# A change to a kernel

A Trainium2 kernel in raw Bass. Each change is traced through the code before it is run; then its result is given, and at the end why.

## The inputs

From the reference program:

~~~python
D_MODEL = 1024
BATCH = 1
SEQ = 256
DEPTH = 2
N_MIXERS = 2
HEAD_DIM = 128
GDN_HEADS = D_MODEL // HEAD_DIM
GDN_CONV = 4
GDN_CHUNK = 64
NSA_Q_HEADS = D_MODEL // HEAD_DIM
NSA_KV_HEADS = NSA_Q_HEADS // 4
CMP_LEN = 32
CMP_STRIDE = 16
SLC_BLOCK = 64
SLC_TOPK = 16
WINDOW = 512
NSA_Q_BLOCK = 64
MEM_TOKENS = 256
MEM_HEADS = 4
NUM_BUCKETS = 32
MAX_DISTANCE = 128
D_FF = ((8 * D_MODEL // 3 + 255) // 256) * 256
FFN_CONV = 3
MEM_WIDTH = MEM_HEADS * HEAD_DIM
MIX_WIDTH = D_MODEL + MEM_WIDTH
GDN_COLS = 4 * GDN_HEADS * HEAD_DIM + 2 * GDN_HEADS
NSA_KV_WIDTH = NSA_KV_HEADS * HEAD_DIM
NSA_COLS = NSA_Q_HEADS * HEAD_DIM + 6 * NSA_KV_WIDTH + 3 * NSA_Q_HEADS
N_GDN = (DEPTH + 1) // 2
N_NSA = DEPTH // 2
EPS = 1e-6
GRID_W = 64
CTX_LEN = 256
HEAD_DIM_2 = 64
ATTN_WIDTH = D_MODEL // 2
N_Q_HEADS = ATTN_WIDTH // HEAD_DIM_2
N_KV_HEADS = 2
Q_GROUP = N_Q_HEADS // N_KV_HEADS
KV_WIDTH = N_KV_HEADS * HEAD_DIM_2
ATTN_SCALE = HEAD_DIM_2 ** -0.5
Q_BLOCK = 128
N_MOD = 9
def setup_inputs(seed=0):
    out = dict(first_inputs(seed))
    for name, value in second_inputs(seed + 1).items():
        if name != "x":
            out[name + "_2"] = value
    return out
def setup_inputs(seed=0):
    import zlib
    import numpy as np
    out = dict(_drawn_inputs(seed))
    spreads = {}
    factors = {'norm_mix_w': 3.047,
     'norm_ffn_w': 2.767,
     'mem_norm_w': 8.0,
     'gdn_norm_w': 4.857,
     'nsa_cmp_pos_k': 8.0,
     'nsa_cmp_pos_v': 10.825,
     'ffn_conv_b': 4.04,
     'ctx_2': 5.216,
     'b_mod_2': 3.765,
     'qk_norm_g_2': 8.0,
     'pool_scale_2': 5.241,
     'v_norm_g_2': 5.536,
     'b_sp_2': 5.444,
     'rel_bias': 2.908}
    for name, (base, spread) in spreads.items():
        noise = np.random.default_rng([zlib.crc32(name.encode()), seed]).standard_normal(out[name].shape)
        drawn = base * np.exp(spread * noise) if base else spread * noise
        out[name] = __import__('jax').numpy.asarray(drawn.astype(out[name].dtype))
    for name, factor in factors.items():
        out[name] = (out[name] * factor).astype(out[name].dtype)
    return out
~~~

## The kernel

This version passes the check below. Parts that the changes do not touch are left out, as marked.

~~~python
import math
import numpy as np
import concourse.bass as bass
from concourse import mybir
F32 = mybir.dt.float32
F32R = mybir.dt.float32r
BF16 = mybir.dt.bfloat16
ALU = mybir.AluOpType
ACT = mybir.ActivationFunctionType
AX_X = mybir.AxisListType.X
P = 128
S = 256
D = 1024
DK = D // P
TT2 = S // P
NH = 8
C = 64
F = 2816
FB = F // P
MEMH = 4
NCMP = (S - 32) // 16 + 1
NMOD = 9 * DK
EPS = 1e-6
SCALE = P ** -0.5
NEG = -1e30
RAW = 3
PAIRS = 2
R = 6
MODS = 4
TILES = 16
BUCKETS = 32
def columns(parts):
    at, out = 0, {}
    for name, width in parts:
        out[name] = (at, at + width)
        at += width
    return out, at
VEC, NVEC = columns([
# ... lines 39 to 42 left out
SMALL, NSMALL = columns([
    ("w_ba", DK * 16), ("w_gate", DK * 24), ("w2_k", P), ("w2_v", P), ("pool_w", 4 * P)])
CST, NCST = columns([
# ... lines 46 to 48 left out
STREAM = [("mem_kv0", 4), ("gdn_in", 18), ("out0", 6), ("ffn0", 33),
# ... lines 50 to 52 left out
NSLOT = sum(n for _, n in STREAM)
class Queue:
    def __init__(self, engine, sem, apart=None):
        self.engine, self.sem, self.n, self.i = engine, sem, 0, None
        self.seen, self.apart = {}, apart
    def wait(self, *ticks):
        for sem, value in ticks:
            if isinstance(value, int):
                if self.seen.get(sem.name, 0) >= value:
                    continue
                self.seen[sem.name] = value
            self.engine.wait_ge(sem, value)
    def done(self, instruction):
        instruction.then_inc(self.sem, 1)
        if self.i is None:
            self.n += 1
            return (self.sem, self.n)
        self.k += 1
        return (self.sem, self.i * self.per + (self.n + self.k))
    def run(self, op, *args, after=(), **kw):
        self.wait(*after)
        if self.apart is not None and self.i is not None:
            self.engine.sem_inc(self.apart, 1)
        return self.done(op(*args, **kw))
    def last(self):
        return (self.sem, self.n)
    def enter(self, i, per):
        self.i, self.per, self.k = i, per, 0
    def leave(self, times):
        assert self.k == self.per
        self.n += times * self.per
        self.i = None
class Ring:
    def __init__(self, raw, high, low, arrived, rounded, split, used):
        self.raw, self.high, self.low = raw, high, low
        self.arrived, self.rounded, self.split_, self.used = arrived, rounded, split, used
        self.g = 0
    def slot(self, i, u):
        at = self.g + u
        high, low = (x[:, at % PAIRS, :].rearrange("p (t c) -> p t c", c=P) for x in (self.high, self.low))
        return (high, low), (self.split_, i * R + (at + 1)), (self.used, i * R + (at + 1))
    def split(self, V, A, i, u, halves=(0, 1)):
# ... lines 95 to 109 left out
def program(nc, src, weights, y_out, scratch):
    def sbuf(name, shape, dt=F32):
        return nc.alloc_sbuf_tensor(name, [P] + shape, dt)
    V = Queue(nc.vector, nc.alloc_semaphore("vector_done"))
    A = Queue(nc.scalar, nc.alloc_semaphore("scalar_done"), apart=nc.alloc_semaphore("apart"))
    T = Queue(nc.tensor, nc.alloc_semaphore("tensor_done"))
    L = Queue(nc.gpsimd, nc.alloc_semaphore("gpsimd_done"))
    ring = Ring(sbuf("raw", [RAW, TILES * P]), sbuf("high", [PAIRS, TILES * P], F32R),
                sbuf("low", [PAIRS, TILES * P], F32R), [nc.alloc_semaphore(f"arrived{r}") for r in range(RAW)],
                nc.alloc_semaphore("halves_rounded"), nc.alloc_semaphore("slots_split"),
                nc.alloc_semaphore("slots_used"))
    ve, ac, te = nc.vector, nc.scalar, nc.tensor
    X = sbuf("X", [DK, S])
    SIDE = sbuf("SIDE", [DK, S])
    at_proj = nc.sbuf_base
    PROJ = sbuf("PROJ", [36, S])
    MIX = sbuf("MIX", [12, S])
    KV = sbuf("KV", [DK, S])
    at_areas = nc.sbuf_base
    AR = [sbuf(f"AR{n}", [2048]) for n in range(5)]
    STATE = sbuf("STATE", [NH, P])
    VNEW = sbuf("VNEW", [NH, P])
# ... lines 132 to 134 left out
    rows = sbuf("rows", [16])
    tab = sbuf("tab", [NH])
    onehot = sbuf("onehot", [512])
    RINV = sbuf("RINV", [S])
    RINV2 = sbuf("RINV2", [S])
    zeros = sbuf("zeros", [512], BF16)
    epsc = sbuf("epsc", [4])
# ... lines 142 to 146 left out
    XH, XL = (nc.alloc_sbuf_tensor_at(name, [P, 12, S], F32R, offset=at_areas + n * 12 * S * 4)
              for n, name in enumerate(("XH", "XL")))
    HIDH, HIDL = (nc.alloc_sbuf_tensor_at(name, [P, 4, S], F32R, offset=at_proj + n * 4 * S * 4)
                  for n, name in enumerate(("HIDH", "HIDL")))
    BH, BL = (nc.alloc_sbuf_tensor_at(name, [P, 2, 960], F32R, offset=at_areas + n * 2 * 1024 * 4)
              for n, name in enumerate(("BH", "BL")))
    MRING = nc.alloc_sbuf_tensor_at("MRING", [P, MODS, D], F32, offset=at_proj + 8 * S * 4)
    ACC = nc.alloc_psum_tensor("ACC", [P, 4, 512], F32)
    WRK = nc.alloc_psum_tensor("WRK", [P, 4, 512], F32)
    def v_(name, k=0, n=None):
        a, b = VEC[name]
        return vec[:, a + k:(a + k + n if n else b)]
    def s_(name):
        return small[:, SMALL[name][0]:SMALL[name][1]]
    def c_(name):
        return cst[:, CST[name][0]:CST[name][1]]
    ident, ones = c_("ident"), c_("ones")
    def heads(ap, h=NH):
        return ap.rearrange("p (h i) -> p h i", h=h)
    def over_rows(ap, h=NH):
        return ap.unsqueeze(1).broadcast_to([ap.shape[0], h, ap.shape[1]])
    def over_cols(ap, n=P):
        return ap.unsqueeze(2).broadcast_to([ap.shape[0], ap.shape[1], n])
    def flat(ps, a, b):
        return ps[:, a:b, :].rearrange("p b c -> p (b c)")
    def everything():
        return [V.last(), A.last(), T.last(), (ring.used, ring.g)]
    loaded = {}
    def load(name, dst, source):
        loaded[name] = (nc.alloc_semaphore("load_" + name), 16)
        nc.sync.dma_start(dst, source).then_inc(loaded[name][0], 16)
    def fill(n):
        nc.sync.dma_start(ring.raw[:, n % RAW, :], weights[n % NSLOT, :, :]).then_inc(ring.arrived[n % RAW], 16)
# ... lines 180 to 191 left out
    def stream_from(n0, n1):
        full = (n1 - n0) // R
        with nc.sync.Fori(0, full) as i:
            for u in range(R):
                nc.sync.wait_ge(ring.split_, i * R + (n0 + u - RAW + 1))
                nc.sync.dma_start(ring.raw[:, (n0 + u) % RAW, :],
                                  weights[bass.ds(i * R + (n0 + u), 1), :, :].rearrange("a p n -> p (a n)")
                                  ).then_inc(ring.arrived[(n0 + u) % RAW], 16)
        for n in range(n0 + full * R, n1):
            nc.sync.wait_ge(ring.split_, n - RAW + 1)
            fill(n)
# ... lines 203 to 209 left out
    for q in (V, A, T):
        q.wait(made, loaded["vec"], loaded["first_cst"])
    def mm(out, lhsT, rhs, start=True, stop=True, **kw):
        return te.matmul(out, lhsT, rhs, start=start, stop=stop, **kw)
    def mm3(out, parts, tile, xh, xl, start, stop, **kw):
        high, low = parts
        mm(out, high[:, tile, :], xh, start, False, **kw)
        mm(out, high[:, tile, :], xl, False, False, **kw)
        return mm(out, low[:, tile, :], xh, False, stop, **kw)
    def next_split(i, u):
        at = ring.g + u + PAIRS
        if isinstance(i, int) and u == held[0]:
            owed.extend([0, 1])
        elif not isinstance(i, int) or at <= NSLOT:
            ring.split(V, A, i, u + PAIRS)
    held = [None]
    owed = []
    def later_split():
        if ring.g + PAIRS - 1 <= NSLOT:
            owed.extend([0, 1])
    def owed_split(n):
        for half in owed[:n]:
            ring.split(V, A, 0, PAIRS - 1, (half,))
        del owed[:n]
    def root_table():
        A.run(ac.activation, epsc[:, 2:3], epsc[:, 3:4], ACT.Sqrt)
    def squares(source, after, blocks=None):
        sq = AR[4][:, :].rearrange("p (k t) -> p k t", t=S)
        A.wait(*after)
        V.wait(*after)
        ticks = []
        for k in range(DK):
            t = A.run(ac.activation, sq[:, k, :], source[:, k, :], ACT.Square, after=[blocks[k]] if blocks else ())
            if k % 2:
                ticks.append(V.run(ve.tensor_tensor, sq[:, k, :], sq[:, k - 1, :], sq[:, k, :], ALU.add, after=[t]))
        return ticks
    def root_of_sums(dst, pairs):
        sums = WRK[:, 3, 0:S]
        for n, t in enumerate(pairs):
            T.wait(t)
            last = mm(sums, ones, AR[4][:, (2 * n + 1) * S:(2 * n + 2) * S], n == 0, n == len(pairs) - 1)
        t = T.done(last)
        owed_split(1)
        return A.run(ac.activation, dst, sums, ACT.Sqrt, scale=1.0 / D, bias=epsc[:, 0:1], after=[t])
    def root_mean_square(dst, pairs):
        return V.run(ve.reciprocal, dst, dst, after=[root_of_sums(dst, pairs)])
    def rms_norm(dst, source, gain, after, shift=None, parts=True, blocks=None):
        T.wait(*after)
        t = root_mean_square(RINV[:, :], squares(source, after, blocks))
        ready = normed(dst, source, gain, RINV, t, shift, parts)
        owed_split(1)
        return ready
    def low_part(k, dst, shift, t):
        return V.run(ve.scalar_tensor_tensor, XL[:, k, :], dst[:, k, :],
                     0.0 if shift is None else shift[:, k:k + 1], XH[:, k, :].bitcast(F32),
                     ALU.add, ALU.subtract, after=[t])
    def high_part(k, dst, shift, t):
        if shift is None:
            return A.run(ac.activation, XH[:, k, :], dst[:, k, :], ACT.Copy, after=[t])
        return A.run(ac.activation, XH[:, k, :], dst[:, k, :], ACT.Identity, bias=shift[:, k:k + 1], after=[t])
    def normed(dst, source, gain, rinv, t, shift=None, parts=True):
        ready = []
# ... lines 272 to 283 left out
    def project_two(n, evacuate, ready, source, gain, blocks, shift=None):
# ... lines 285 to 287 left out
        def norm():
            root = root_of_sums(RINV2[:, :], pairs)
            def rest():
                t = V.run(ve.reciprocal, RINV2[:, :], RINV2[:, :], after=[root])
                ticks.extend(normed(dst, source, gain, RINV2, t, parts=False))
            return rest
# ... lines 294 to 300 left out
        ready = [low_part(k, dst, shift, highs[k]) for k in range(DK)]
        owed_split(2)
        T.wait(free)
        return ready
    def head_norm(blocks, half, divisor, factor, after):
        n = 4 * len(blocks)
        sq = [AR[p // 2][:, (p % 2) * 1024:(p % 2 + 1) * 1024].rearrange("p (k t) -> p k t", t=S) for p in range(4)]
        sel = AR[3][0:16, :].rearrange("p (h c) -> p h c", c=C if half else P)
        made = V.run(ve.tensor_copy, sel[:, 0:16, :], over_cols(ident[0:16, 0:16], C if half else P), after=after)
        sums = WRK[0:16, 3, 0:S]
        T.wait(*after)
        for p, piece in enumerate(blocks):
            t = A.run(ac.activation, sq[p], piece, ACT.Square, after=after)
            T.wait(t)
            for k in range(4):
                b = 4 * p + k
                pick = c_("pick_half")[:, 14 - 2 * b:30 - 2 * b] if half else c_("pick")[:, 15 - b:31 - b]
                last = mm(sums, pick, sq[p][:, k, :], b == 0, b == n - 1)
        r = RINV[0:16, :]
        t = A.run(ac.activation, r, sums, ACT.Sqrt, scale=1.0 / divisor, bias=epsc[0:16, 0:1], after=[T.done(last)])
        t = V.run(ve.reciprocal, r, r, after=[t, made])
        T.wait(t)
        sel = AR[3][0:16, :].rearrange("p (b c) -> p b c", c=P)
        for p, piece in enumerate(blocks):
            space = (ACC if p < 2 else WRK)[:, 2 * (p % 2):2 * (p % 2) + 2, :]
            for k in range(4):
                last = mm(space[:, k // 2, (k % 2) * S:(k % 2 + 1) * S], sel[:, 4 * p + k, :], r)
            t = T.done(last)
            V.wait(t)
            factor(p, piece, space.rearrange("p b (k t) -> p (b k) t", t=S))
        return V.last()
    def steps(n, body, per):
# ... lines 333 to 343 left out
        ring.g += n
    def project(n, evacuate, reader, per, ready=(), banks=(), beside={}):
        base, c = reader.n, per[reader]
        def body(i, u):
            parts, made, used = ring.slot(i, u)
            bank = u % 3
            if isinstance(i, int) and u < 3:
                T.wait(*banks[u:u + 1])
            else:
                T.wait((reader.sem, i * (R * c) + (base + c * (u - 2))))
            T.wait(made)
            for b in range(2):
                for k in range(DK):
                    if u == 0 and b == 0:
                        T.wait(*ready[k:k + 1])
                    last = mm3(WRK[:, bank, b * S:(b + 1) * S], parts, b * DK + k, XH[:, k, :], XL[:, k, :],
                               k == 0, k == DK - 1)
            last.then_inc(used[0], 1)
            rest = beside[u]() if isinstance(i, int) and u in beside else None
            evacuate(i, u, WRK[:, bank, :].rearrange("p (b t) -> p b t", b=2), used)
            if rest is not None:
                rest()
        steps(n, body, per)
        return [(reader.sem, max(base + c * max(m + 1, 0), 0)) for m in range(n - 3, n)] if n % 3 == 0 else None
    def to_proj(dst, off=0):
        def evacuate(i, u, bank, ready):
            next_split(i, u)
            A.run(ac.activation, dst[:, bass.ds(i * (2 * R) + (2 * u + off), 2), :], bank, ACT.Copy, after=[ready])
        return evacuate
    def open_sums(after):
        T.wait(*after)
        for b in range(4):
            mm(ACC[:, b, :], zeros[:, 0:P], zeros[:, :], skip_group_check=True)
    def add_down(parts, source):
        for kk in range(2):
            for m in range(DK):
                last = mm3(ACC[:, m // 2, (m % 2) * S:(m % 2 + 1) * S], parts, kk * DK + m, *source(kk),
                           False, True, skip_group_check=True)
        return last
    def last_down(parts, source, used):
        ticks = []
        for m in range(DK):
            for kk in range(2):
                last = mm3(ACC[:, m // 2, (m % 2) * S:(m % 2 + 1) * S], parts, kk * DK + m, *source(kk),
                           False, True, skip_group_check=True)
            if m % 2 and m < DK - 1:
                ticks.append(T.done(last))
        last.then_inc(used[0], 1)
        return ticks + [used]
# ... lines 393 to 413 left out
    def add_sums(dst, ready, gate=None):
        for m in range(DK):
            V.wait(ready[m // 2])
            s = ACC[:, m // 2, (m % 2) * S:(m % 2 + 1) * S]
            if gate is None:
                V.run(ve.tensor_tensor, dst[:, m, :], s, dst[:, m, :], ALU.add)
            else:
                V.run(ve.scalar_tensor_tensor, dst[:, m, :], s, gate[:, m:m + 1], dst[:, m, :], ALU.mult, ALU.add)
        return [(V.sem, V.n - DK + 1 + m) for m in range(DK)]
    def feed_forward(conv, after, vectors=(), ready=(), beside=None, early=None):
        hid = AR[3][:, 0:4 * S].rearrange("p (j t) -> p j t", t=S)
        V.wait(*after)
# ... lines 426 to 431 left out
        def up(i, j, u):
# ... lines 433 to 449 left out
            else:
# ... lines 451 to 453 left out
                if j:
                    parts_of(i, j - 1, t)
                def col(tap):
                    at = VEC["ffn_conv"][0] + (conv * 3 + tap) * FB if tap < 3 else VEC["ffn_bias"][0] + conv * FB
                    return vec[:, bass.ds(i * 4 + (at + j), 1)]
# ... lines 459 to 463 left out
        def silu(i, j):
            out = hid[:, j % 4, :]
            return A.run(ac.activation, out, out, ACT.Silu, after=[(V.sem, i * (4 * cv) + (base_v + cv * j + 2))])
        def by_value(j, t):
            out = hid[:, j % 4, :]
            return V.run(ve.tensor_tensor, out, out, WRK[:, j % 4, S:2 * S], ALU.mult, after=[t])
        def parts_of(i, j, t):
            out = hid[:, j % 4, :]
            if not isinstance(i, int) or i or j >= 4:
                A.wait((ring.used, i * R + (base_u + 3 * ((j - 4) // 2) + 5)))
            t = A.run(ac.activation, HIDH[:, j % 4, :], out, ACT.Copy, after=[t])
            V.run(ve.tensor_tensor, HIDL[:, j % 4, :], out, HIDH[:, j % 4, :].bitcast(F32), ALU.subtract, after=[t])
        def down(i, p, u):
            parts, made, used = ring.slot(i, u)
            T.wait(made, (V.sem, i * (4 * cv) + (base_v + cv * (2 * p + 2))))
            add_down(parts, lambda kk: (HIDH[:, (2 * p + kk) % 4, :], HIDL[:, (2 * p + kk) % 4, :])
                     ).then_inc(used[0], 1)
            next_split(i, u)
# ... lines 482 to 503 left out
        if vectors:
            modulation_rest(vectors, trips)
        if beside is not None:
            beside()
        if conv is not None or not beside:
            root_table()
        parts, made, used = ring.slot(0, 0)
        T.wait(made, (V.sem, base_v + cv * FB))
        ticks = last_down(parts, lambda kk: (HIDH[:, (FB - 2 + kk) % 4, :], HIDL[:, (FB - 2 + kk) % 4, :]), used)
        ring.g += 1
        later_split()
        if beside is not None:
            owed_split(2)
        return ticks
    mod_used = nc.alloc_semaphore("mod_blocks_used")
    mod_arrived = [nc.alloc_semaphore(f"mod_arrived{r}") for r in range(MODS)]
    taken = [0]
    COND = {"c": VNEW[:, :, :].rearrange("p h d -> p (h d)"), "c_ctx": STATE[:, :, :].rearrange("p h d -> p (h d)")}
    def modulation_loads(vectors, trips, after):
        each, first, rest = vectors[0:3]
        n, g = each * trips + rest, taken[0]
        G = Queue(nc.gpsimd, None)
        G.wait(*after)
        def fetch(i, u):
            if not isinstance(i, int) or g + u >= MODS:
                nc.gpsimd.wait_ge(mod_used, i * MODS + (g + u - MODS + 1))
            nc.gpsimd.dma_start(MRING[:, (g + u) % MODS, :],
                                src["wmod"][bass.ds(i * MODS + (first + u), 1), :, :].rearrange("a p k -> p (a k)")
                                ).then_inc(mod_arrived[(g + u) % MODS], 16)
# ... lines 533 to 538 left out
    def modulation_block(vectors, i, per_trip, u):
        what, dst = vectors[3:5]
        g = taken[0] + u
        V.wait((mod_arrived[g % MODS], i * (16 * per_trip // MODS) + 16 * (g // MODS + 1)))
        at = vectors[1] + u
        ve.scalar_tensor_tensor(MRING[:, g % MODS, :], MRING[:, g % MODS, :], 1.0, COND[what], ALU.mult, ALU.mult,
                                accum_out=dst[:, bass.ds(i * per_trip + at, 1)]).then_inc(mod_used, 1)
    def modulation_products(vectors, i, quarter):
        each = vectors[0]
        assert each % MODS == 0
        for b in range(each // 4):
            modulation_block(vectors, i, each, quarter * (each // 4) + b)
    def modulation_rest(vectors, trips):
        each, _, rest = vectors[0:3]
        for u in range(rest):
            modulation_block(vectors, 0, 0, each * trips + u)
        taken[0] += each * trips + rest
    def attend(units):
        copied, weighted = [], []
        for n in range(len(units) + 2):
# ... lines 559 to 564 left out
            if 1 <= n <= len(units):
# ... lines 566 to 568 left out
                tot = u["stats"][:, count:2 * count]
                t = V.run(ve.reciprocal, tot, tot, after=[weighted[n - 1]])
                if u["gate"] is not None:
                    t = V.run(ve.tensor_tensor, tot, tot, u["gate"], ALU.mult, after=[t])
# ... lines 573 to 575 left out
                for h in range(count):
                    for kt in range(kts):
                        at = h * kts + kt
                        last = te.transpose(space[:, at // 4, (at % 4) * P:(at % 4 + 1) * P],
                                            prob[:, h, kt * P:(kt + 1) * P], ident)
                copied.append(A.run(ac.activation, u["turned"],
                                    flat(space, 0, count * kts // 4).rearrange("p (h k q) -> p h k q", h=count, k=kts),
                                    ACT.Copy, after=[T.done(last)]))
            if n < len(units):
                u = units[n]
                view, prob = u["view"], u["prob"]
                count = view.shape[1]
                mx, tot = u["stats"][:, 0:count], u["stats"][:, count:2 * count]
                t = V.run(ve.tensor_reduce, mx, view, AX_X, ALU.max, after=[scored])
                t = V.run(ve.tensor_scalar, mx, mx, -u["scale"], None, ALU.mult, after=[t])
                for h in range(count):
                    t = A.run(ac.activation, prob[:, h, :], view[:, h, :], ACT.Exp, bias=mx[:, h:h + 1],
                              scale=u["scale"], accum_out=tot[:, h:h + 1], after=[t])
                weighted.append(t)
    def memory_units(qm):
        vtok = MIX[:, 8:12, :].rearrange("p b t -> p (b t)").rearrange("p (m h d) -> p m h d", m=TT2, h=MEMH)
        PT = AR[1][:, :].rearrange("p (h m q) -> p h m q", h=MEMH, m=TT2)
        def unit(a):
            space = WRK[:, 2 * a:2 * a + 2, :]
            def scores():
                for h in range(MEMH):
                    last = mm(space[:, h // 2, (h % 2) * S:(h % 2 + 1) * S], qm[h][:, a * P:(a + 1) * P], KV[:, h, :])
                return T.done(last)
            def values():
                T.wait(V.last())
                for h in range(MEMH):
                    for m in range(TT2):
                        last = mm(ACC[:, h // 2, (h % 2) * S:(h % 2 + 1) * S], vtok[:, m, h, :], PT[:, h, m, :],
                                  m == 0, m == TT2 - 1)
                A.run(ac.activation, MIX[:, 8:12, :], flat(ACC, 0, 2).rearrange("p (h q) -> p h q", h=MEMH), ACT.Copy,
                      after=[T.done(last)])
            return dict(scores=scores, space=space, view=flat(space, 0, 2).rearrange("p (h k) -> p h k", h=MEMH),
                        prob=heads(AR[0][:, a * 1024:(a + 1) * 1024], MEMH), stats=tiny[:, 288 + 16 * a:304 + 16 * a],
                        scale=SCALE, gate=None, turned=PT[:, :, :, a * P:(a + 1) * P], values=values if a else None)
        return [unit(a) for a in range(TT2)]
    def memory_input(layer, after):
        mem_n = AR[3][:, :].rearrange("p (k t) -> p k t", t=S)
        return rms_norm(mem_n, SIDE, v_("mem_norm", layer * DK, DK), after)
    def memory_keys(layer, ready, blocks):
        return project_two(4, to_proj(KV), ready, X, v_("norm_mix", layer * DK, DK), blocks)
    def memory_values():
        T.wait(A.last(), V.last())
        for m in range(TT2):
            for h in range(MEMH):
                last = te.transpose(ACC[:, m, h * P:(h + 1) * P], KV[:, MEMH + h, m * P:(m + 1) * P], ident)
        t = A.run(ac.activation, MIX[:, 8:12, :].rearrange("p b t -> p (b t)"), flat(ACC, 0, 2), ACT.Copy,
                  after=[T.done(last)])
        V.wait(t)
        T.wait(t)
    def gated_delta_mixer(ready):
        for q in (V, A, T):
            q.wait(loaded["cst"])
        H = AR[3][:, :].rearrange("p (k t) -> p k t", t=S)
        def conv_silu(i, u, bank, ready):
            next_split(i, u)
            block = i * (2 * R) + 2 * u
            A.run(ac.activation, before(block), before(block), ACT.Silu, after=[(V.sem, i * (6 * R) + (base + 6 * u))])
            def tap(b, j):
                return vec[:, bass.ds(block + (b + VEC["gdn_conv"][0] + j * 3 * NH), 1)]
            def out(b, j=3):
                return PROJ[:, bass.ds(block + (b + 2), 1), 3 - j:S].rearrange("p a t -> p (a t)")
            for b in range(2):
                t = A.run(ac.activation, out(b), bank[:, b, :], ACT.Copy, scale=tap(b, 3), after=[ready])
            for b in range(2):
                for j in range(3):
                    t = V.run(ve.scalar_tensor_tensor, out(b, j), bank[:, b, 0:S - 3 + j], tap(b, j), out(b, j),
                              ALU.mult, ALU.add, after=[t])
        def before(block):
            return PROJ[:, bass.ds(block, 2), :]
        base = V.n
        banks = project(12, conv_silu, V, {V: 6, A: 3}, ready=ready)
        A.run(ac.activation, PROJ[:, 24:26, :], PROJ[:, 24:26, :], ACT.Silu, after=[V.last()])
        def z_and_queries(i, u, bank, ready):
            next_split(i, u)
            at = (26 + 2 * u) % 36
            A.run(ac.activation, PROJ[:, at:at + 2, :], bank, ACT.Copy, after=[ready])
        project(6, z_and_queries, A, {A: 1}, banks=banks)
        memory_values()
        T.wait(loaded["small"])
        ba = tiny[:, 0:32].rearrange("p (t c) -> p t c", t=2)
        wba = s_("w_ba").rearrange("p (k c) -> p k c", c=16)
        for a in range(TT2):
            for k in range(DK):
                last = mm(WRK[:, 3, a * 16:(a + 1) * 16], H[:, k, a * P:(a + 1) * P], wba[:, k, :], k == 0, k == DK - 1)
        V.run(ve.tensor_copy, tiny[:, 0:32], WRK[:, 3, 0:32], after=[T.done(last)])
        q, k, v, z = (PROJ[:, 8 * n + 2:8 * n + 10, :] for n in range(4))
        ev = everything()
        qk = [PROJ[:, 4 * n + 2:4 * n + 6, :] for n in range(4)]
        ev = [head_norm(qk, False, 1, lambda n, piece, spread: V.run(
            ve.scalar_tensor_tensor, piece, spread, SCALE if n < 2 else 1.0, piece, ALU.mult, ALU.mult), ev)]
        beta = tiny[:, 32:48].rearrange("p (t h) -> p t h", t=2)
        g = tiny[:, 48:64].rearrange("p (t h) -> p t h", t=2)
        w0 = tiny[:, 64:80].rearrange("p (t h) -> p t h", t=2)
        w1 = tiny[:, 80:96].rearrange("p (t h) -> p t h", t=2)
        V.wait(loaded["rows"])
        A.wait(loaded["rows"])
        t = A.run(ac.activation, beta, ba[:, :, 0:8], ACT.Exp, scale=-1.0, after=ev)
        t = V.run(ve.tensor_scalar, beta, beta, 1.0, None, ALU.add, after=[t])
        t = V.run(ve.reciprocal, beta, beta, after=[t])
        t = V.run(ve.tensor_tensor, w0, ba[:, :, 8:16], over_rows(rows[:, 8:16], 2), ALU.add, after=[t])
        ta = A.run(ac.activation, w1, w0, ACT.Abs, after=[t])
        ta = A.run(ac.activation, w1, w1, ACT.Exp, scale=-1.0, after=[ta])
        ta = A.run(ac.activation, w1, w1, ACT.Ln, bias=epsc[:, 1:2], after=[ta])
        ea = A.run(ac.activation, rows[:, 0:8], rows[:, 0:8], ACT.Exp)
        t = V.run(ve.scalar_tensor_tensor, g, w0, 0.0, w1, ALU.max, ALU.add, after=[ta])
        t = V.run(ve.scalar_tensor_tensor, g, g, -1.0, over_rows(rows[:, 0:8], 2), ALU.mult, ALU.mult, after=[t, ea])
        T.wait(t)
        for a in range(TT2):
            mm(WRK[:, 0, a * 8:a * 8 + 8], c_("tri"), g[:, a, :])
            last = mm(WRK[:, 0, 16 + a * 8:24 + a * 8], c_("half"), g[:, a, :])
        gc = tiny[:, 96:112].rearrange("p (t h) -> p t h", t=2)
        gtot = tiny[:, 112:128].rearrange("p (t h) -> p t h", t=2)
        t = V.run(ve.tensor_copy, tiny[:, 96:128], WRK[:, 0, 0:32], after=[T.done(last)])
        bg = tiny[:, 128:144].rearrange("p (t h) -> p t h", t=2)
        kg = tiny[:, 144:160].rearrange("p (t h) -> p t h", t=2)
        ta = A.run(ac.activation, bg, gc, ACT.Exp, after=[t])
        V.run(ve.tensor_tensor, bg, bg, beta, ALU.mult, after=[ta])
        t = V.run(ve.tensor_tensor, kg, gtot, gc, ALU.subtract)
        small_done = A.run(ac.activation, kg, kg, ACT.Exp, after=[t])
        EA, EG, LT = AR[1], AR[2], AR[3]
        fre = everything()
        eg_done = []
        for a in range(TT2):
            work = heads(AR[0][:, a * 1024:(a + 1) * 1024])
            E = heads(EA[:, a * 1024:(a + 1) * 1024])
            G = heads(EG[:, a * 1024:(a + 1) * 1024])
            L = heads(LT[:, a * 1024:(a + 1) * 1024])
            tok = slice(a * P, (a + 1) * P)
            t = V.run(ve.tensor_tensor, work, over_rows(c_("tri")), over_cols(g[:, a, :]), ALU.mult, after=fre)
            T.wait(t, *fre)
            for b in range(2):
                last = mm(ACC[:, b, :], ones, AR[0][:, a * 1024 + b * 512:a * 1024 + (b + 1) * 512])
            t = T.done(last)
            gsum = flat(ACC, 0, 2).rearrange("p (h i) -> p h i", h=NH)
            te_ = A.run(ac.activation, G, gsum, ACT.Exp, after=[t])
            t = V.run(ve.tensor_tensor, E, gsum, over_cols(gc[:, a, :]), ALU.subtract, after=[te_])
            t = V.run(ve.tensor_tensor, E, E, over_rows(c_("neg")), ALU.add, after=[t])
            decayed = A.run(ac.activation, E, E, ACT.Exp, after=[t])
            t = V.run(ve.tensor_tensor, work, over_rows(ident), over_cols(beta[:, a, :]), ALU.mult, after=[t])
            T.wait(t)
            for b in range(2):
                mm(ACC[:, 2 + b, :], c_("before"), AR[0][:, a * 1024 + b * 512:a * 1024 + (b + 1) * 512])
            for h in range(NH):
                mm(WRK[:, h // 4, (h % 4) * P:(h % 4 + 1) * P], k[:, h, tok], k[:, h, tok])
            for h in range(NH):
                last = mm(WRK[:, 2 + h // 4, (h % 4) * P:(h % 4 + 1) * P], k[:, h, tok], q[:, h, tok])
            t = T.done(last)
            t = V.run(ve.tensor_tensor, L, flat(ACC, 2, 4).rearrange("p (h i) -> p h i", h=NH), E, ALU.mult, after=[t, decayed])
            V.run(ve.tensor_tensor, L, flat(WRK, 0, 2).rearrange("p (h i) -> p h i", h=NH), L, ALU.mult, after=[t])
            t = V.run(ve.tensor_tensor, E, flat(WRK, 2, 4).rearrange("p (h i) -> p h i", h=NH), E, ALU.mult)
            fre = [t, te_]
        AT = EA
        gl = tiny[:, 160:192].rearrange("p (n h) -> p n h", n=4)
        for a in range(TT2):
            G = heads(EG[:, a * 1024:(a + 1) * 1024])
            for r in range(2):
                V.run(ve.tensor_copy, gl[:, 2 * a + r, :], G[:, :, r * C + C - 1], after=fre)
            V.run(ve.tensor_tensor, q[:, :, a * P:(a + 1) * P], q[:, :, a * P:(a + 1) * P], G, ALU.mult, after=fre)
        TI, TTr, PM = AR[2], AR[4], AR[0]
        t = V.last()
        for a in range(TT2):
            V.run(ve.tensor_copy, heads(TI[:, a * 1024:(a + 1) * 1024]), over_rows(ident), after=[t])
            V.run(ve.tensor_copy, heads(TTr[:, a * 1024:(a + 1) * 1024]), over_rows(ident))
        T.wait(V.last())
        base = V.n
# ... lines 746 to 778 left out
        KB, KD, VB = AR[3], AR[2], AR[0]
        U = v.rearrange("p b t -> p (b t)")
        WT = k.rearrange("p b t -> p (b t)")
        done = V.last()
        T.wait(done)
        for a in range(TT2):
# ... lines 785 to 796 left out
            V.run(ve.tensor_tensor, heads(KD[:, cols]), kt, over_cols(kg[:, a, :]), ALU.mult, after=[small_done])
            V.run(ve.tensor_tensor, heads(VB[:, cols]), vt, over_cols(beta[:, a, :]), ALU.mult)
        T.wait(V.last())
        moved = []
        for a in range(TT2):
# ... lines 802 to 809 left out
            V.run(ve.tensor_copy, U[:, cols], flat(bank, 0, 2), after=[t])
            A.run(ac.activation, WT[:, cols], flat(bank, 2, 4), ACT.Copy, after=[t])
        qm = [PROJ[:, b, :] for b in (34, 35, 0, 1)]
        space, PT = WRK[:, 2:4, :], AR[3][:, :].rearrange("p (h m q) -> p h m q", h=MEMH, m=TT2)
        scores = flat(space, 0, 2).rearrange("p (h k) -> p h k", h=MEMH)
        memory = {}
        def memory_piece(a, piece):
            prob = heads(AR[0][:, a * 1024:(a + 1) * 1024], MEMH)
            mx, tot = tiny[:, 288 + 16 * a:292 + 16 * a], tiny[:, 292 + 16 * a:296 + 16 * a]
            if piece == 0:
                T.wait(*([memory["copied"]] if a else ()))
                for h in range(MEMH):
                    last = mm(scores[:, h, :], qm[h][:, a * P:(a + 1) * P], KV[:, h, :])
                memory["scored"] = T.done(last)
            elif piece == 1:
                t = V.run(ve.tensor_reduce, mx, scores, AX_X, ALU.max, after=[memory["scored"]])
                t = V.run(ve.tensor_scalar, mx, mx, -SCALE, None, ALU.mult, after=[t])
                for h in range(MEMH):
                    memory["exp"] = A.run(ac.activation, prob[:, h, :], scores[:, h, :], ACT.Exp, bias=mx[:, h:h + 1],
                                          scale=SCALE, accum_out=tot[:, h:h + 1], after=[t])
            elif piece == 2:
                t = V.run(ve.reciprocal, tot, tot, after=[memory["exp"]])
                memory["prob"] = V.run(ve.tensor_tensor, prob, prob, over_cols(tot, S), ALU.mult, after=[t])
            elif piece == 3:
                T.wait(memory["prob"])
                for h in range(MEMH):
# ... lines 836 to 839 left out
            else:
                memory["copied"] = A.run(ac.activation, PT[:, :, :, a * P:(a + 1) * P],
                                         flat(space, 0, 2).rearrange("p (h m q) -> p h m q", h=MEMH, m=TT2), ACT.Copy,
                                         after=[memory["turned"]])
        ready = [V.last(), A.last()]
        T.wait(*ready)
        state = STATE[:, :, :].rearrange("p h d -> p (h d)")
        for n in range(S // C):
# ... lines 848 to 864 left out
            for h in range(NH):
                last = mm(ACC[:, 2 + n % 2, h * C:(h + 1) * C], VNEW[rows_, h, :], AT[rows_, at[h]],
                          False, True, skip_group_check=True)
            out_t = T.done(last)
            if n < S // C - 1:
# ... lines 870 to 873 left out
                s1 = V.run(ve.tensor_tensor, STATE[:, :, :], STATE[:, :, :], over_cols(gl[:, n, :]), ALU.mult, after=[out_t])
                t = V.run(ve.tensor_tensor, state, flat(ACC, 0, 2), state, ALU.add, after=[t, s1])
            else:
                memory_piece(a, 3)
            ob = A.run(ac.activation, MIX[:, 0:8, n * C:(n + 1) * C], heads(ACC[:, 2 + n % 2, :]), ACT.Copy, after=[out_t])
            memory_piece(a, 4 if r else 1)
            T.wait(t, ob)
# ... lines 881 to 888 left out
        ev = everything()
# ... lines 890 to 893 left out
        V.run(ve.tensor_tensor, o, o, z, ALU.mult, after=[t, tz])
    def bias_table():
        T.wait(loaded["tab"], loaded["onehot"])
        last = mm(WRK[0:NH, 3, :], tab[0:BUCKETS + 1, :], onehot[0:BUCKETS + 1, :])
        t = A.run(ac.activation, tiny[0:NH, :], WRK[0:NH, 3, :], ACT.Copy, after=[T.done(last), V.last()])
        T.wait(t)
        put = nc.alloc_semaphore("bias_line_stored")
        loaded["table"] = (nc.alloc_semaphore("bias_table_loaded"), 16)
# ... lines 902 to 905 left out
        nc.gpsimd.dma_start(PROJ[:, 24:36, :].rearrange("p b t -> p (b t)").rearrange("p (h y) -> p h y", h=NH), over
                            ).then_inc(loaded["table"][0], 16)
    def sparse_mixer(ready):
        H = AR[3][:, :].rearrange("p (k t) -> p k t", t=S)
        table = PROJ[:, 24:36, :].rearrange("p b t -> p (b t)").rearrange("p (h y) -> p h y", h=NH)
        project(12, to_proj(PROJ), A, {A: 1}, ready=ready)
        memory_values()
        A.wait(loaded["table"])
        q, kvp, qm = PROJ[:, 0:8, :], PROJ[:, 8:20, :], [PROJ[:, 20 + h, :] for h in range(MEMH)]
        ev = everything()
# ... lines 916 to 940 left out
        for n in range(2):
            for s in range(2):
                u = 2 * n + s
                parts, made, used = ring.slot(0, u)
                T.wait(made, windows[n], *ev)
                for l in range(16):
                    at = slice((s * 16 + l) * 30, (s * 16 + l) * 30 + 30)
# ... lines 948 to 971 left out
        vt_done = A.run(ac.activation, AR[2][:, 0:1024], flat(WRK, 0, 2), ACT.Copy, after=[T.done(last)])
        T.wait(loaded["table"], qs)
        flip = c_("flip")
        PCT = MIX[:, 0:8, :]
# ... lines 976 to 1017 left out
            def scores():
                y0 = P * (1 - a)
                for b in range(2):
                    mm(sc[:, 2 * b:2 * b + 2, :], flip, table[:, g * 4 + 2 * b:g * 4 + 2 * b + 2, y0:y0 + nk],
                       skip_group_check=True)
                for h in range(4):
                    last = mm(sc[:, h, :], q[:, g * 4 + h, a * P:(a + 1) * P], kvp[:, kblock, 0:nk], False, True,
                              skip_group_check=True)
                return T.done(last)
            def values():
                for h in range(4):
                    mm(out[:, g * 4 + h, :], vtok[:, 0, j, :], PTs[:, h, 0, :], False, True, skip_group_check=True)
                    last = mm(out[:, g * 4 + h, P:S], vtok[:, 1, j, :], PTs[:, h, 1, P:S], False, True,
                              skip_group_check=True)
                if j >= 2:
                    V.run(ve.tensor_copy, MIX[:, 4 * g:4 * g + 4, :], out[:, 4 * g:4 * g + 4, :], after=[T.done(last)])
# ... lines 1034 to 1037 left out
    def modulation_of(layer, part, which):
        if which == "c_ctx":
            return modc[:, part * DK:(part + 1) * DK]
        return mods[:, layer * NMOD + part * DK:layer * NMOD + (part + 1) * DK]
    def add_bias(dst, first, n):
        V.run(ve.tensor_tensor, dst, dst, v_("b_mod", first, n), ALU.add, after=[(mod_used, taken[0])])
    def input_gain(layer, n, which, after=()):
        V.run(ve.scalar_tensor_tensor, gainA[:, :], modulation_of(layer, 3 * n + 1, which), 1.0,
              v_("norm_g", (layer * 3 + n) * DK, DK), ALU.add, ALU.mult, after=[V.last()] + list(after))
        return gainA
    def modulated(source, layer, n, which, blocks):
        dst = AR[3][:, :].rearrange("p (k t) -> p k t", t=S)
        ev = everything() if blocks is None else []
        input_gain(layer, n, which, ev)
        return rms_norm(dst, source, gainA, ev, modulation_of(layer, 3 * n, which), blocks=blocks)
    def half_ffn(stream, layer, n, which, blocks=None, vectors=(), ready=None, beside=None, early=None):
        free = everything()
        gate = tiny[:, 320:328]
        V.run(ve.tensor_scalar, gate, modulation_of(layer, 3 * n + 2, which), 0.5, None, ALU.mult, after=[V.last()])
        if ready is None:
            ready = modulated(stream, layer, n, which, blocks)
        return add_sums(stream, feed_forward(None, free, vectors, ready, beside, early), gate)
    def attention_and_pool(ready, blocks):
        KK = PROJ[:, 4:8, :].rearrange("p b t -> p (b t)").rearrange("p (g t) -> p g t", g=2)
        VT = PROJ[:, 8:10, :].rearrange("p b t -> p (b t)")
# ... lines 1063 to 1081 left out
        ready = project_two(2, keys_values(0), ready, X, gain, blocks, modulation_of(0, 3, "c"))
# ... lines 1083 to 1099 left out
        ev = everything()
# ... lines 1101 to 1103 left out
        L.run(nc.gpsimd.memset, pa, 0.0, after=ev)
# ... lines 1105 to 1116 left out
        ev = [head_norm([PROJ[:, 0:4, :], PROJ[:, 4:8, :]], True, C, lambda n, piece, spread: V.run(
            ve.scalar_tensor_tensor, piece, spread, v_("qk_norm", n, 1), piece, ALU.mult, ALU.mult), ev)]
        T.wait(*ev)
        for b in range(4):
            mm(WRK[:, b // 2, (b % 2) * S:(b % 2 + 1) * S], c_("rope"), PROJ[:, b, :])
# ... lines 1122 to 1131 left out
        ev = everything()
        T.wait(*ev)
        for kt in range(4):
            last = te.transpose(WRK[:, 3, kt * P:(kt + 1) * P], VT[:, kt * P:(kt + 1) * P], ident)
# ... lines 1136 to 1139 left out
        def unit(g, a):
            space = ACC if a == 0 else WRK
            def scores():
                for h in range(4):
                    part = slice(((g * 4 + h) % 2) * C, ((g * 4 + h) % 2 + 1) * C)
                    last = mm(space[:, h, :], PROJ[part, (g * 4 + h) // 2, a * P:(a + 1) * P], KK[part, g, :])
                return T.done(last)
            def values():
                for h in range(4):
                    part = slice(((g * 4 + h) % 2) * C, ((g * 4 + h) % 2 + 1) * C)
                    for kt in range(4):
                        last = mm(WRK[part, h // 2, 0:S], vtok[:, kt, g * C:(g + 1) * C], PTs[:, h, kt, :],
                                  kt == 0, kt == 3)
                T.wait(A.run(ac.activation, MIX[:, 2 * g:2 * g + 2, :], WRK[:, 0:2, 0:S], ACT.Copy, after=[T.done(last)]))
            return dict(scores=scores, space=space, view=space[:, :, :], prob=heads(AR[0 if a == 0 else 3][:, :], 4),
                        stats=tiny[:, 336 + 8 * a:344 + 8 * a], scale=C ** -0.5, gate=None,
# ... lines 1156 to 1165 left out
    def gmlp(blocks):
        T.wait(*modulated(X, 1, 1, "c", blocks))
        def gelu(i, u, bank, ready):
            next_split(i, u)
            A.run(ac.activation, PROJ[:, bass.ds(i * (2 * R) + 2 * u, 2), :], bank, ACT.Gelu_apprx_tanh, after=[ready])
        project(8, gelu, A, {A: 1})
        u, v = PROJ[:, 0:8, :], PROJ[:, 8:16, :]
        VN = AR[3][:, :].rearrange("p (k t) -> p k t", t=S)
# ... lines 1174 to 1179 left out
        t = A.run(ac.activation, AR[1][:, :], flat(ACC, 0, 4), ACT.Copy, after=[T.done(last), V.last()])
        T.wait(t, loaded["bsp"], loaded["w_sp"])
        wsp = KV[:, 0:4, :].rearrange("p b t -> p (b t)").rearrange("p (g q) -> p g q", g=NH)
        for a in range(TT2):
# ... lines 1184 to 1193 left out
    H = AR[3][:, :].rearrange("p (k t) -> p k t", t=S)
    G = nc.gpsimd
# ... lines 1196 to 1198 left out
    ready = normed(H, SIDE, v_("mem_norm", 0, DK), RINV, t)
    ring.split(V, A, 0, 1)
    for q_ in (A, V):
        q_.wait(loaded["x"])
    gated_delta_mixer(memory_keys(0, ready, None))
    G.wait_ge(V.sem, V.n)
    G.wait_ge(T.sem, T.n)
    for name in ("c", "c_ctx"):
        loaded[name] = (nc.alloc_semaphore("load_" + name), 16)
        G.dma_start(COND[name], src[name].partition_broadcast(P)).then_inc(loaded[name][0], 16)
    blocks = add_sums(X, out_projection(6, everything()))
    free = everything()
    ready = rms_norm(H, X, v_("norm_ffn", 0, DK), [], blocks=blocks)
# ... lines 1212 to 1215 left out
    def memory_norm():
        bias_table()
        inputs.append(memory_input(1, [(ring.used, ring.g)]))
    blocks = add_sums(X, feed_forward(0, free, (8, 0, 0, "c_ctx", modc), ready, memory_norm))
    sparse_mixer(memory_keys(1, inputs[-1], blocks))
    load_side = nc.alloc_semaphore("in_context")
# ... lines 1222 to 1224 left out
    loaded["w_sp"] = (nc.alloc_semaphore("load_w_sp"), 16)
    nc.scalar.wait_ge(A.sem, A.n)
    nc.scalar.dma_start(KV[:, 0:4, :], src["w_sp"].rearrange("p (k t) -> p k t", t=S)).then_inc(loaded["w_sp"][0], 16)
    blocks = add_sums(X, out_projection(6, everything()))
    free = everything()
    ready = rms_norm(H, X, v_("norm_ffn", DK, DK), [], blocks=blocks)
    def context_norm():
        add_bias(modc[:, :], 0, 5 * DK)
        add_bias(mods[:, 0:5 * DK], 0, 5 * DK)
        V.wait(V.last(), (ring.used, ring.g))
        A.wait(V.last(), (ring.used, ring.g), (load_side, 16))
        inputs.append(modulated(SIDE, 0, 0, "c_ctx", [V.last()] * DK))
    blocks = add_sums(X, feed_forward(1, free, (8, 0, 0, "c", mods), ready, context_norm))
    def final_norm():
        V.wait(rms_norm(X, X, v_("final_norm"), [], parts=False, blocks=blocks)[-1])
    ready = []
    def tokens_norm():
        for q_ in (V, A):
            q_.wait((ring.used, ring.g))
        ready.extend(modulated(X, 0, 0, "c", [V.last()] * DK))
    half_ffn(SIDE, 0, 0, "c_ctx", vectors=(8, 40, 0, "c", mods), ready=inputs[-1], beside=tokens_norm, early=final_norm)
    def context_input():
        add_bias(mods[:, 5 * DK:15 * DK], 5 * DK, 10 * DK)
        for q_ in (V, A):
            q_.wait((ring.used, ring.g), V.last())
        inputs.append(modulated(SIDE, 0, 1, "c_ctx", [V.last()] * DK))
# ... lines 1251 to 1255 left out
    loaded["bsp"] = (nc.alloc_semaphore("load_bsp"), 16)
    G.dma_start(VNEW[0:1, :, :].rearrange("p h d -> p (h d)"), src["bsp"].unsqueeze(0)).then_inc(loaded["bsp"][0], 16)
    V.wait(V.last())
    blocks = half_ffn(X, 1, 0, "c", blocks)
# ... lines 1260 to 1262 left out
    stored = nc.alloc_semaphore("out_stored")
# ... lines 1264 to 1313 left out
def fm(x):
    x = np.asarray(x)
    return x.reshape(-1, P).T
def in_slots(w):
    n = w.shape[1] // 256
    return w.reshape(DK, P, n, 2, P).transpose(2, 1, 3, 0, 4).reshape(n, P, TILES * P)
def up_slots(w):
    return w.reshape(DK, P, 2, FB, P).transpose(3, 1, 2, 0, 4).reshape(FB, P, TILES * P)
def down_slots(w):
    return w.reshape(-1, 2, P, D).transpose(0, 2, 1, 3).reshape(-1, P, TILES * P)
def ffn_slots(up, down):
    u, d = up_slots(up), down_slots(down)
    order = [u[0:2]]
    for p in range(1, FB // 2):
        order += [u[2 * p:2 * p + 2], d[p - 1:p]]
    return np.concatenate(order + [d[FB // 2 - 1:]])
def kernel(**inputs):
# ... lines 1331 to 1354 left out
    parts.update(ffn2c=ff[0, 0], ffn2=ff[0, 0], ffn3=ff[0, 1], ffn4=ff[1, 0], ffn5=ff[1, 1])
# ... lines 1356 to 1382 left out
    aps = {k: nc.dram_tensor("in_" + k, a.shape, F32, kind="ExternalInput").ap() for k, a in arrays.items()}
    y = nc.dram_tensor("y", (P, DK, S), F32, kind="ExternalOutput").ap()
    scratch = nc.dram_tensor("bias_line", (NH, 512), F32, kind="Internal").ap()
# ... lines 1386 to 1389 left out
~~~

## The check

Each version is built for the chip and then run in the instruction-level simulator with its race detector on. The run must end, and the outputs must be finite and agree with the reference within bounds. A version can fail by a data race, a semaphore race, a deadlock, NaN or inf, wrong values, a read of memory that it has not written, or a refusal by the build. The simulator fills memory that was never written with NaN and refuses most reads of bytes that still belong to an earlier tile. The race detector takes semaphore waits and drains, with what follows from them, as order. Queue order serves between TensorE's matmuls and transposes, except in the row-tile case below; on another engine it does not order a compute instruction's write after an earlier compute instruction's read, whatever the distance. It also counts as data races, when nothing orders them, two engines on one PSUM bank and 32-partition quadrant, reads included; two matmuls from different row tiles of one tiling mode into one bank and quadrant; and two Pool instructions in which different Q7 cores both read or both write the same 16 partitions, the cores being counted from each operand's start partition. A wait on an engine's compute instruction covers its earlier compute instructions. Most reads of SBUF or PSUM bytes last written under another tensor's name are refused, padding included.

## Change 1, to the kernel above

~~~diff
--- before.py
+++ after.py
@@ -639,12 +639,11 @@
                 return vec[:, bass.ds(block + (b + VEC["gdn_conv"][0] + j * 3 * NH), 1)]
             def out(b, j=3):
                 return PROJ[:, bass.ds(block + (b + 2), 1), 3 - j:S].rearrange("p a t -> p (a t)")
-            for b in range(2):
-                t = A.run(ac.activation, out(b), bank[:, b, :], ACT.Copy, scale=tap(b, 3), after=[ready])
-            for b in range(2):
-                for j in range(3):
-                    t = V.run(ve.scalar_tensor_tensor, out(b, j), bank[:, b, 0:S - 3 + j], tap(b, j), out(b, j),
-                              ALU.mult, ALU.add, after=[t])
+            t = [A.run(ac.activation, out(b), bank[:, b, :], ACT.Copy, scale=tap(b, 3), after=[ready]) for b in range(2)]
+            for j in range(3):
+                for b in range(2):
+                    t[b] = V.run(ve.scalar_tensor_tensor, out(b, j), bank[:, b, 0:S - 3 + j], tap(b, j), out(b, j),
+                                 ALU.mult, ALU.add, after=[t[b]])
         def before(block):
             return PROJ[:, bass.ds(block, 2), :]
         base = V.n
~~~

### Trace

1. The diff has one hunk, in `conv_silu` of `gated_delta_mixer`.
- The two ScalarE copies now keep their ticks in a list `t[0]`, `t[1]`; operands and `after=[ready]` are unchanged.
- The VectorE loops are swapped to `j` outside, `b` inside. Each op waits on `t[b]` instead of the single running `t`.
- Touched: PSUM `WRK[:, bank, :]` (halves b = 0, 1), `PROJ` blocks `block+2` and `block+3`, `vec` taps, semaphores `scalar_done` and `vector_done`.

2. Counts. Each step still has 3 ScalarE ops (Silu, two copies) and 6 VectorE ops. This matches `project(12, conv_silu, V, {V: 6, A: 3}, ...)`, so `assert self.k == self.per` holds. Shapes, engines and operand memories are the same as before: one PSUM tensor input, one SBUF tensor input, an SBUF pointer scalar. No new name is read.

3. Layout of the bank. `WRK` is `[P, 4, 512]` F32, so each index of dim 1 is 512 × 4 = 2048 bytes, one bank. `project` passes `WRK[:, bank, :].rearrange("p (b t) -> p b t", b=2)` with `bank = u % 3`. So `bank[:, 0, :]` is columns 0–255 and `bank[:, 1, :]` is columns 256–511 of the same bank, on all 128 partitions, hence all four quadrants.

4. The old order, first step (u = 0, bank 0). Let a be the `scalar_done` count and `base` the `vector_done` count before the step. The body of `steps` is left out; the relative ticks below follow from `Queue.done`.
- Silu is a+1, copy b=0 is a+2, copy b=1 is a+3.
- After the old loop `t` was a+3, so the first VectorE op waited for both ScalarE reads of bank 0 to complete.

5. The new order, same step.
- V1 (j=0, b=0): waits `scalar_done` ≥ a+2, reads `bank[:, 0, 0:253]`, ticks base+1.
- V2 (j=0, b=1): waits `scalar_done` ≥ a+3, reads `bank[:, 1, 0:253]`, ticks base+2.
- V3 (j=1, b=0) waits base+1; V4 waits base+2; V5 waits base+3; V6 waits base+4.

6. Is V1 ordered against the ScalarE copy b=1, which reads columns 256–511 of bank 0?
- V1's only wait is `after=[t[b]]` with `t[0]` = a+2. That covers the copy b=0 and earlier ScalarE work, not a+3.
- VectorE's earlier waits concern earlier ticks: the preceding op on its queue, from `next_split(i, u)`, is traced before the copies. The lines of `split` are left out. A wait there on a+3 is unlikely from the printed order, since that tick is produced afterwards in the same step.
- In the other direction, the copy b=1 waits only on `ready`, the `slots_used` tick from `last.then_inc(used[0], 1)`. It does not wait on V1.
- V1 becomes runnable as soon as copy b=0 completes; the copy b=1 needs only `ready`. A VectorE read and a ScalarE read of one bank and quadrant stand unordered.

7. Do disjoint columns or read-against-read excuse it? The Trainium skill, "PSUM — Partial Sum Buffer", states that any two engines on one bank and quadrant collide, a ScalarE read with a VectorE read included, whether they touch the same bytes or different columns; only another quadrant or bank is clean. The check counts the same pairing as a data race. Here the quadrants coincide, so the fault is real.

8. Middle and last steps. At u = 1 the bank is 1, at u = 3 it is 0 again, and at step 11 (i = 1, u = 5 with R = 6) it is 2 with `block` = 22. Each has V1 waiting on the step's second ScalarE tick and the third free, so the pair recurs in all 12 steps.

9. Read-modify-write chains on `PROJ`. `out(0, j)` lies in block `block+2` and `out(1, j)` in `block+3`, which are disjoint. Each chain waits on its own previous writer through `t[b]`: V1→V3→V5 and V2→V4→V6. The tap order j = 0, 1, 2 per block is kept, so the values are the same.

10. Downstream waits. The next Silu waits `base + 6 * u`, the previous step's V6. TensorE's reuse of a bank waits `base + c * (u - 2)`; at u = 3 that is base+6. V6 no longer chains through V5, but the check takes a wait on an engine's instruction as covering its earlier ones, so V5 is included. ScalarE's reads reach TensorE through V2's wait on a+3. The closing Silu on `PROJ[:, 24:26, :]` waits `V.last()`.

11. Deadlock. Every new wait names a tick traced earlier, on ScalarE or on VectorE itself, so no cycle arises.

12. Weighing. The build, counts, values and SBUF chains hold. One fault remains: V1's read of `WRK` bank `u % 3` against ScalarE's copy b=1 from the same bank, with no semaphore between them. The missing order exists on every schedule and first appears at step u = 0. The forecast is a data race, reported as a PSUM bank conflict.

Verdict before the run: it fails with a data race (chance of passing: 4 in 100).

### Result

The version failed with a data race.

~~~text
PsumBankConflict: PSUM bank conflict (core 0): DVE READ(WRK) and the earlier Activation READ(WRK) both use PSUM bank 4, partitions 0-31, and nothing orders them: the earlier instruction is Activation instruction #55 and engine DVE is only synchronized with Activation instructions through #54.
Prior Instruction I-701 : ACT Activation out=[dt.float32@PROJ_set:R[Activation_tmp_699][[9216, 128], [1, 256]]] in=[dt.float32@WRK_set+256:[[2048, 128], [1, 256]], 0, dt.float32@vec_set:R[Activation_tmp_691][[599, 128], [1, 1]], 0] func=ActivationFunctionType.Copy  update:S[scalar_done]++1
Current Instruction I-717 : DVE TensorScalarPtr out=[dt.float32@PROJ_set:R[DVE_tmp_715][[9216, 128], [1, 253]]] in=[dt.float32@WRK_set:[[2048, 128], [1, 253]], dt.float32@vec_set:R[DVE_tmp_722][[599, 128], [1, 1]], dt.float32@PROJ_set:R[DVE_tmp_715][[9216, 128], [1, 253]]] op0=AluOpType.mult reverse0=False op1=AluOpType.add reverse1=False apply_transpose=False is_tensor_scalar_addr=False is_scalar_tensor_tensor=True is_tensor_tensor_scan=False negate_second_output=False  update:S[vector_done]++1
~~~

## Trying a fix

Steps 6 and 7 found it: Activation #55, I-701, is the copy b=1 reading WRK+256, while DVE I-717, reading WRK, is synchronized only through #54. Both chains must start after `t[1]`, the later ScalarE tick, which covers both copies; the swapped loops can stay.

~~~diff
--- before.py
+++ after.py
@@ -641,4 +641,5 @@
                 return PROJ[:, bass.ds(block + (b + 2), 1), 3 - j:S].rearrange("p a t -> p (a t)")
             t = [A.run(ac.activation, out(b), bank[:, b, :], ACT.Copy, scale=tap(b, 3), after=[ready]) for b in range(2)]
+            t = [t[1]] * 2
             for j in range(3):
                 for b in range(2):
~~~

The first VectorE read of each bank now waits for both ScalarE reads, in all 12 steps, and the two chains then run interleaved on their own ticks. No instruction or increment is added, so the counts of 6 and 3 hold. The remaining risk is a wait on an older VectorE tick while the next increment is pending; those increments come from one engine in order, so a semaphore race is unlikely. Chance of passing: 94 in 100.

The patched version passed the check.

The run confirms that starting both chains after the second copy's tick closes the race with the swapped loops kept; the patched version was not run on a chip. It cures the fault. It gives up the overlap of the first half's `j=0` op with the copy of the second half, which the bank rule forbids. No other printed place needs the same mend.

## Why change 1 failed

The deciding rule is in the check and in the Trainium skill, "PSUM — Partial Sum Buffer": two engines may not use one bank and quadrant unordered, reads included, even at disjoint columns.

The same copies stand in the passing kernel, where the single `t` held the tick of the last copy, so the first VectorE op waited for both.

A chip would be harmed if the reads overlap (not run): the page states that such a collision raises `PSUM_COLLISION` and that colliding readers mostly get wrong data.

The trace in hindsight. Steps 6 and 7 decided the case and hold. Steps 4 and 8 rested on the left-out `steps`, and step 6 on the left-out `split`; the message confirms that no wait there covers the second copy. Steps 9 to 11 are supported by the patched version, which keeps the swapped loops and passes. The recurrence in all 12 steps claimed in step 8 was not shown, since one pair is reported. No second fault was named.

To carry over. When one running tick is split into a tick per half, check whether the halves share a PSUM bank and quadrant; if so, every access by one engine to that bank and quadrant must be ordered, in one direction or the other, against every access by the other engine, reads included. Here the first VectorE read waits for the last ScalarE read.
